# One completion semaphore for all the key, value and log-forget stores issued from the GpSimd queue

A Trainium2 kernel in raw Bass, reviewed for correctness before it was run.

## The reference

~~~python
import math
import jax, jax.numpy as jnp
from jax import lax
import numpy as np
D_MODEL = 1024
BATCH = 1
SEQ = 1024
DEPTH = 1
DEC_BATCH = 1
DEC_SEQ = 64
PAST_LEN = 2048
CHUNK = 64
HEAD_DIM = 64
SWA_HEADS = 8
SWA_KV_HEADS = 2
SWA_GROUP = SWA_HEADS // SWA_KV_HEADS
WINDOW = 128
WIN_CHUNKS = WINDOW // CHUNK
BAND = (WIN_CHUNKS + 1) * CHUNK
FOX_HEADS = 8
FOX_BLOCK = 128
N_BUCKETS = 32
MAX_DISTANCE = 128
D_FF = -(-8 * D_MODEL // (3 * 256)) * 256
EPS = 1e-6
NEG = -1e30
SCALE = HEAD_DIM ** -0.5
FORGET_BIAS = 3.0
QA_W = SWA_HEADS * HEAD_DIM
KVA_W = SWA_KV_HEADS * HEAD_DIM
FOX_W = FOX_HEADS * HEAD_DIM
F_OFF = QA_W + 2 * KVA_W + 3 * FOX_W
N_IN = F_OFF + FOX_HEADS + 2 * D_MODEL
kernel_name = 'hybrid_swa_sink_fox_stream_step'
def rmsnorm(x, g):
    xf = x.astype(jnp.float32)
    xf = xf * lax.rsqrt(jnp.mean(xf * xf, axis=-1, keepdims=True) + EPS)
    return (xf * g.astype(jnp.float32)).astype(x.dtype)
def t5_bucket(rel):
    half = N_BUCKETS // 2
    max_exact = half // 2
    ret = jnp.where(rel > 0, half, 0)
    n = jnp.abs(rel)
    nf = jnp.maximum(n, 1).astype(jnp.float32)
    large = max_exact + (jnp.log(nf / max_exact) / math.log(MAX_DISTANCE / max_exact)
                         * (half - max_exact)).astype(jnp.int32)
    large = jnp.minimum(large, half - 1)
    return ret + jnp.where(n < max_exact, n, large)
def t5_bias(rel_table, rel):
    b = rel_table[t5_bucket(rel)].astype(jnp.float32)
    b = b.reshape(rel.shape[0], rel.shape[1], SWA_KV_HEADS, SWA_GROUP)
    return jnp.transpose(b, (2, 3, 0, 1))
def in_proj(h, w_in, b_in):
    B, T, _ = h.shape
    z = jnp.einsum('btd,dn->btn', h, w_in) + b_in
    splits = [QA_W, QA_W + KVA_W, QA_W + 2 * KVA_W, QA_W + 2 * KVA_W + FOX_W,
              QA_W + 2 * KVA_W + 2 * FOX_W, F_OFF, F_OFF + FOX_HEADS, F_OFF + FOX_HEADS + D_MODEL]
    qa, ka, va, qb, kb, vb, fl, ga, gb = jnp.split(z, splits, axis=-1)
    qa = qa.reshape(B, T, SWA_KV_HEADS, SWA_GROUP, HEAD_DIM)
    ka = ka.reshape(B, T, SWA_KV_HEADS, HEAD_DIM)
    va = va.reshape(B, T, SWA_KV_HEADS, HEAD_DIM)
    qb = qb.reshape(B, T, FOX_HEADS, HEAD_DIM)
    kb = kb.reshape(B, T, FOX_HEADS, HEAD_DIM)
    vb = vb.reshape(B, T, FOX_HEADS, HEAD_DIM)
    lf = jax.nn.log_sigmoid(fl.astype(jnp.float32))
    return qa, ka, va, qb, kb, vb, lf, ga, gb
def sink_attention(q, k, v, bias, mask, sink):
    s = jnp.einsum('nqkgd,nskd->nkgqs', q, k).astype(jnp.float32) * SCALE + bias
    s = jnp.where(mask, s, NEG)
    sk = sink.astype(jnp.float32).reshape(SWA_KV_HEADS, SWA_GROUP)[None, :, :, None, None]
    m = jnp.maximum(jnp.max(s, axis=-1, keepdims=True), sk)
    p = jnp.exp(s - m)
    p = p / (jnp.sum(p, axis=-1, keepdims=True) + jnp.exp(sk - m))
    return jnp.einsum('nkgqs,nskd->nqkgd', p.astype(v.dtype), v)
def fox_attend(q, k, v, cq, ck, q_pos, k_pos):
    s = jnp.einsum('bqhd,bshd->bhqs', q, k).astype(jnp.float32) * SCALE
    s = s + jnp.transpose(cq, (0, 2, 1))[..., :, None] - jnp.transpose(ck, (0, 2, 1))[..., None, :]
    s = jnp.where(k_pos[None, :] <= q_pos[:, None], s, NEG)
    p = jax.nn.softmax(s, axis=-1)
    return jnp.einsum('bhqs,bshd->bqhd', p.astype(v.dtype), v)
def merge_and_ffn(x, ya, yb, ga, gb, w_oa, w_ob, w_out, g_ffn, w_gu, w_down):
    ya_d = jnp.einsum('bte,ed->btd', ya, w_oa)
    yb_d = jnp.einsum('bte,ed->btd', yb, w_ob)
    merged = jax.nn.sigmoid(ga) * ya_d + jax.nn.sigmoid(gb) * yb_d
    x = x + jnp.einsum('btd,de->bte', merged, w_out)
    h = rmsnorm(x, g_ffn)
    a, u = jnp.split(jnp.einsum('btd,df->btf', h, w_gu), 2, axis=-1)
    return x + jnp.einsum('btf,fd->btd', jax.nn.silu(a) * u, w_down)
def layer_prompt(x, g_mix, w_in, b_in, rel_table, sink, w_oa, w_ob, w_out, g_ffn, w_gu, w_down):
    B, T, _ = x.shape
    nC = T // CHUNK
    h = rmsnorm(x, g_mix)
    qa, ka, va, qb, kb, vb, lf, ga, gb = in_proj(h, w_in, b_in)
    q = qa.reshape(B * nC, CHUNK, SWA_KV_HEADS, SWA_GROUP, HEAD_DIM)
    pad = ((0, 0), (WIN_CHUNKS * CHUNK, 0), (0, 0), (0, 0))
    kp = jnp.pad(ka, pad).reshape(B, nC + WIN_CHUNKS, CHUNK, SWA_KV_HEADS, HEAD_DIM)
    vp = jnp.pad(va, pad).reshape(B, nC + WIN_CHUNKS, CHUNK, SWA_KV_HEADS, HEAD_DIM)
    kband = jnp.concatenate([kp[:, i:i + nC] for i in range(WIN_CHUNKS + 1)], axis=2)
    vband = jnp.concatenate([vp[:, i:i + nC] for i in range(WIN_CHUNKS + 1)], axis=2)
    kband = kband.reshape(B * nC, BAND, SWA_KV_HEADS, HEAD_DIM)
    vband = vband.reshape(B * nC, BAND, SWA_KV_HEADS, HEAD_DIM)
    j = jnp.arange(BAND, dtype=jnp.int32)
    i = jnp.arange(CHUNK, dtype=jnp.int32)
    bias = t5_bias(rel_table, (j[None, :] - WIN_CHUNKS * CHUNK) - i[:, None])
    kvalid = (jnp.arange(nC, dtype=jnp.int32)[:, None] * CHUNK + j[None, :] - WIN_CHUNKS * CHUNK) >= 0
    mask = jnp.broadcast_to(kvalid[None], (B, nC, BAND)).reshape(B * nC, 1, 1, 1, BAND)
    ya = sink_attention(q, kband, vband, bias, mask, sink).reshape(B, T, QA_W)
    c = jnp.cumsum(lf, axis=1)
    k_pos = jnp.arange(T, dtype=jnp.int32)
    def fox_block(bi):
        start = bi * FOX_BLOCK
        qs = lax.dynamic_slice_in_dim(qb, start, FOX_BLOCK, axis=1)
        cq = lax.dynamic_slice_in_dim(c, start, FOX_BLOCK, axis=1)
        q_pos = start + jnp.arange(FOX_BLOCK, dtype=jnp.int32)
        return fox_attend(qs, kb, vb, cq, c, q_pos, k_pos)
    yb = lax.map(fox_block, jnp.arange(T // FOX_BLOCK, dtype=jnp.int32))
    yb = jnp.transpose(yb, (1, 0, 2, 3, 4)).reshape(B, T, FOX_W)
    x = merge_and_ffn(x, ya, yb, ga, gb, w_oa, w_ob, w_out, g_ffn, w_gu, w_down)
    state = (ka[:, T - WINDOW:], va[:, T - WINDOW:], kb, vb, lf.astype(x.dtype))
    return x, state
def layer_sample(x, ck_a, cv_a, ck_b, cv_b, clf_b, g_mix, w_in, b_in, rel_table, sink,
                 w_oa, w_ob, w_out, g_ffn, w_gu, w_down):
    Bd, Tn, _ = x.shape
    h = rmsnorm(x, g_mix)
    qa, ka, va, qb, kb, vb, lf, ga, gb = in_proj(h, w_in, b_in)
    q_pos = PAST_LEN + jnp.arange(Tn, dtype=jnp.int32)
    ka_all = jnp.concatenate([ck_a, ka], axis=1)
    va_all = jnp.concatenate([cv_a, va], axis=1)
    ka_pos = jnp.concatenate([PAST_LEN - WINDOW + jnp.arange(WINDOW, dtype=jnp.int32), q_pos])
    bias = t5_bias(rel_table, ka_pos[None, :] - q_pos[:, None])
    qc = q_pos // CHUNK
    kc = ka_pos // CHUNK
    mask = ((kc[None, :] <= qc[:, None]) & (kc[None, :] >= qc[:, None] - WIN_CHUNKS))[None, None, None]
    ya = sink_attention(qa, ka_all, va_all, bias, mask, sink).reshape(Bd, Tn, QA_W)
    kb_all = jnp.concatenate([ck_b, kb], axis=1)
    vb_all = jnp.concatenate([cv_b, vb], axis=1)
    c = jnp.cumsum(jnp.concatenate([clf_b.astype(jnp.float32), lf], axis=1), axis=1)
    kb_pos = jnp.arange(PAST_LEN + Tn, dtype=jnp.int32)
    yb = fox_attend(qb, kb_all, vb_all, c[:, PAST_LEN:], c, q_pos, kb_pos).reshape(Bd, Tn, FOX_W)
    x = merge_and_ffn(x, ya, yb, ga, gb, w_oa, w_ob, w_out, g_ffn, w_gu, w_down)
    state = (ka_all[:, Tn:], va_all[:, Tn:], kb, vb, lf.astype(x.dtype))
    return x, state
def setup_inputs(seed: int = 0) -> dict:
    key = jax.random.key(seed)
    ks = jax.random.split(key, 20)
    f32 = jnp.float32
    def nrm(k, shape, scale):
        return jax.random.normal(k, shape, f32) * scale
    x_prompt = nrm(ks[0], (BATCH, SEQ, D_MODEL), 1.0)
    x_sample = nrm(ks[1], (DEC_BATCH, DEC_SEQ, D_MODEL), 1.0)
    cache_swa_k = nrm(ks[2], (DEPTH, DEC_BATCH, WINDOW, SWA_KV_HEADS, HEAD_DIM), 1.0)
    cache_swa_v = nrm(ks[3], (DEPTH, DEC_BATCH, WINDOW, SWA_KV_HEADS, HEAD_DIM), 1.0)
    cache_fox_k = nrm(ks[4], (DEPTH, DEC_BATCH, PAST_LEN, FOX_HEADS, HEAD_DIM), 1.0)
    cache_fox_v = nrm(ks[5], (DEPTH, DEC_BATCH, PAST_LEN, FOX_HEADS, HEAD_DIM), 1.0)
    cache_fox_logf = jax.nn.log_sigmoid(FORGET_BIAS + nrm(ks[6], (DEPTH, DEC_BATCH, PAST_LEN, FOX_HEADS), 0.3))
    g_mix = 1.0 + nrm(ks[7], (DEPTH, D_MODEL), 0.02)
    w_in = nrm(ks[8], (DEPTH, D_MODEL, N_IN), D_MODEL ** -0.5)
    w_in = w_in.at[:, :, F_OFF:F_OFF + FOX_HEADS].multiply(0.1)
    b_in = nrm(ks[9], (DEPTH, N_IN), 0.02).at[:, F_OFF:F_OFF + FOX_HEADS].add(FORGET_BIAS)
    rel_bias = nrm(ks[10], (N_BUCKETS, SWA_HEADS), 0.1)
    sinks = nrm(ks[11], (DEPTH, SWA_HEADS), 0.5)
    w_oa = nrm(ks[12], (DEPTH, QA_W, D_MODEL), QA_W ** -0.5)
    w_ob = nrm(ks[13], (DEPTH, FOX_W, D_MODEL), FOX_W ** -0.5)
    w_out = nrm(ks[14], (DEPTH, D_MODEL, D_MODEL), D_MODEL ** -0.5)
    g_ffn = 1.0 + nrm(ks[15], (DEPTH, D_MODEL), 0.02)
    w_gu = nrm(ks[16], (DEPTH, D_MODEL, 2 * D_FF), D_MODEL ** -0.5)
    w_down = nrm(ks[17], (DEPTH, D_FF, D_MODEL), D_FF ** -0.5)
    g_final = 1.0 + nrm(ks[18], (D_MODEL,), 0.02)
    return {'x_prompt': x_prompt, 'x_sample': x_sample,
            'cache_swa_k': cache_swa_k, 'cache_swa_v': cache_swa_v,
            'cache_fox_k': cache_fox_k, 'cache_fox_v': cache_fox_v, 'cache_fox_logf': cache_fox_logf,
            'g_mix': g_mix, 'w_in': w_in, 'b_in': b_in, 'rel_bias': rel_bias, 'sinks': sinks,
            'w_oa': w_oa, 'w_ob': w_ob, 'w_out': w_out, 'g_ffn': g_ffn, 'w_gu': w_gu,
            'w_down': w_down, 'g_final': g_final}
def reference(x_prompt, x_sample, cache_swa_k, cache_swa_v, cache_fox_k, cache_fox_v, cache_fox_logf,
              g_mix, w_in, b_in, rel_bias, sinks, w_oa, w_ob, w_out, g_ffn, w_gu, w_down, g_final):
    xp = x_prompt
    xs = x_sample
    p_ak, p_av, p_bk, p_bv, p_lf = [], [], [], [], []
    s_ak, s_av, s_bk, s_bv, s_lf = [], [], [], [], []
    for l in range(DEPTH):
        xp, (ak, av, bk, bv, lf) = layer_prompt(
            xp, g_mix[l], w_in[l], b_in[l], rel_bias, sinks[l],
            w_oa[l], w_ob[l], w_out[l], g_ffn[l], w_gu[l], w_down[l])
        p_ak.append(ak); p_av.append(av); p_bk.append(bk); p_bv.append(bv); p_lf.append(lf)
        xs, (ak, av, bk, bv, lf) = layer_sample(
            xs, cache_swa_k[l], cache_swa_v[l], cache_fox_k[l], cache_fox_v[l], cache_fox_logf[l],
            g_mix[l], w_in[l], b_in[l], rel_bias, sinks[l],
            w_oa[l], w_ob[l], w_out[l], g_ffn[l], w_gu[l], w_down[l])
        s_ak.append(ak); s_av.append(av); s_bk.append(bk); s_bv.append(bv); s_lf.append(lf)
    y_prompt = rmsnorm(xp, g_final)
    y_sample = rmsnorm(xs, g_final)
    return (y_prompt, y_sample,
            jnp.stack(p_ak), jnp.stack(p_av), jnp.stack(p_bk), jnp.stack(p_bv), jnp.stack(p_lf),
            jnp.stack(s_ak), jnp.stack(s_av), jnp.stack(s_bk), jnp.stack(s_bv), jnp.stack(s_lf))
_drawn_inputs = setup_inputs
def setup_inputs(seed=0):
    import zlib
    import numpy as np
    out = dict(_drawn_inputs(seed))
    spreads = {}
    factors = {'cache_fox_logf': 64.0,
     'g_mix': 2.847,
     'rel_bias': 8.0,
     'sinks': 64.0,
     'g_ffn': 3.899,
     'g_final': 8.402}
    for name, (base, spread) in spreads.items():
        noise = np.random.default_rng([zlib.crc32(name.encode()), seed]).standard_normal(out[name].shape)
        drawn = base * np.exp(spread * noise) if base else spread * noise
        out[name] = __import__('jax').numpy.asarray(drawn.astype(out[name].dtype))
    for name, factor in factors.items():
        out[name] = (out[name] * factor).astype(out[name].dtype)
    return out
~~~

## The kernel before

This version passed the check below.

Parts that the change does not touch are left out, as marked.

~~~python
from contextlib import ExitStack
import concourse.bass as bass
from concourse import mybir
F32 = mybir.dt.float32
F32R = mybir.dt.float32r
ALU = mybir.AluOpType
ACT = mybir.ActivationFunctionType
AX_X = mybir.AxisListType.X
P = 128
D = 1024
KD = D // P
SEQ, DEC, PAST = 1024, 64, 2048
T = SEQ + DEC
NPT = SEQ // P
NT = NPT + 1
HD = 64
CHUNK, WINDOW = 64, 128
FF = 2816
NFF = FF // P
EPS = 1e-6
NEG = -1e30
LOWEST = -3e38
SCALE = HD ** -0.5
N_BUCKETS, MAX_DISTANCE = 32, 128
QA, KA, VA, QB, KB, VB = 0, 4, 5, 6, 10, 14
NZ = 18
F_OFF = NZ * P
GATE_A = F_OFF + 8
GATE_B = GATE_A + D
N_IN = GATE_B + D
THIRDS = [(0, 384), (384, 768), (768, T)]
GROUPS = [(0, 4, 0, 512, [(0, 512)]), (4, 5, 512, 576, [(0, 288), (288, 576)])]
NG = 576
REL = 384
CH_B = 0
CH_G = [NZ, NZ + 98]
OFF_C, OFF_D, OFF_E, OFF_F, PER_GROUP = 0, 24, 32, 76, 98
# ... lines 38 to 56 left out
def build_program(nc, x_prompt, x_sample, cache_swa_k, cache_swa_v, cache_fox_k, cache_fox_v, cache_fox_logf,
# ... lines 58 to 72 left out
    clf = cache_fox_logf.rearrange("l b (t p) h -> p (l b t) h", p=P)
    pk_fox = p_fox_k.rearrange("l b (t p) h d -> p (l b t) (h d)", p=P)
    pv_fox = p_fox_v.rearrange("l b (t p) h d -> p (l b t) (h d)", p=P)
    sk_fox = s_fox_k.rearrange("l b s h d -> (l b s) (h d)")
    sv_fox = s_fox_v.rearrange("l b s h d -> (l b s) (h d)")
    plf = p_fox_logf.rearrange("l b (t p) h -> p (l b t) h", p=P)
    slf = s_fox_logf.rearrange("l b s h -> (l b s) h")
    pk_swa = p_swa_k.rearrange("l b s h d -> (l b s) (h d)")
    pv_swa = p_swa_v.rearrange("l b s h d -> (l b s) (h d)")
    sk_swa = s_swa_k.rearrange("l b s h d -> (l b s) (h d)")
    sv_swa = s_swa_v.rearrange("l b s h d -> (l b s) (h d)")
    yp = y_prompt.rearrange("a (t p) d -> (a t) p d", p=P)
    ys = y_sample.rearrange("a s d -> (a s) d")
    h_save = nc.dram_tensor("h_save", [2, P, KD, T], F32, kind="Internal").ap()
    negc_d = nc.dram_tensor("negc_d", [8, T + PAST], F32, kind="Internal").ap()
    relrow_d = nc.dram_tensor("relrow_d", [8, REL], F32, kind="Internal").ap()
    with ExitStack() as ctx:
# ... lines 90 to 125 left out
        ROW = T * 4
# ... lines 127 to 142 left out
        bias_rev = place("bias_rev", [P, 8, 256], at=Z0 + 16 * ROW)
        sprob = place("sprob", [P, 2, PAST + DEC], at=R0)
        o_tok = place("o_tok", [P, 2, P], at=R0 + 16896)
        negc_p = place("negc_p", [P, 2, SEQ], at=R0 + 17920)
        negc_g = place("negc_g", [P, 2, SEQ], at=R0 + 26112)
        negc_s = place("negc_s", [DEC, 2, PAST + DEC], at=R0 + 34304)
        kc_raw = place("kc_raw", [P, PAST // P, P], at=R0 + 51200)
        vc = place("vc", [P, PAST // P, P], at=R0 + 59392)
        probT = place("probT", [P, 2, T], at=Z0 + KA * ROW)
        bias_cur = place("bias_cur", [P, 4, 256], at=R0 + 26112)
        qa_cur = place("qa_cur", [P, 2, T], at=R0 + 51200)
        ka_dup = place("ka_dup", [P, 2, T + WINDOW], at=R0 + 67584)
        va_tok = place("va_tok", [P, NT + 1, P], at=R0 + 77312)
        ka_cur = place("ka_cur", [P, T + WINDOW], at=R0 + 82432)
        va_cur = place("va_cur", [P, NT + 1, HD], at=R0 + 87296)
        ka_out = place("ka_out", [P, 2, P], at=R0 + 89856 + 0)
        ck_sb = place("ck_sb", [P, P], at=R0 + 90880)
        qb_cur = place("qb_cur", [P, T], at=R0 + 67584)
        kb_cur = place("kb_cur", [P, T], at=R0 + 71936)
        kb_tok = place("kb_tok", [P, NT, P], at=R0 + 76288)
        vb_tok = place("vb_tok", [P, NT, P], at=R0 + 80896)
        kcT = place("kcT", [P, PAST], at=R0 + 85504)
        vb_cur = place("vb_cur", [P, T], at=R0)
# ... lines 166 to 187 left out
        ps = ctx.enter_context(nc.psum_tensor("ps", [P, 8, 512], F32))
        sems = {}
        def sem(name):
            if name not in sems:
                sems[name] = ctx.enter_context(nc.semaphore(name))
# ... lines 193 to 198 left out
        N_SMALL = 11
# ... lines 200 to 204 left out
        for g in range(2):
            for t in range(NT):
                for e in range(2):
                    R = rows_of(t)
                    lo, hi = 64 * e, 64 * e + 64
                    if t < NPT:
                        a, b, c0 = (P * (t - 1), P * (t + 1), 0) if t else (0, P, P)
                        v = [va_cur[:, j, :] for j in range(max(t - 1, 0), t + 1)]
                    else:
                        a, b, c0 = SEQ, T + WINDOW, 0
                        v = [va_cur[:, NPT, :], va_cur[0:DEC, NPT + 1, :]]
                    w = b - a
                    swa_units.append(dict(
# ... lines 218 to 222 left out
        for t in range(NT):
            for e in range(2):
                R = rows_of(t)
                lo, hi = 64 * e, 64 * e + 64
                if t < NPT:
                    parts = [(0, P * t, negc_p[:, e, 0:P * t])] if t else []
                    parts.append((P * t, P, negc_g[:, e, P * t:P * t + P]))
                    pieces = [dict(w=P * (t + 1), keys=kb_cur[lo:hi, 0:P * (t + 1)], parts=parts)]
                    v = [vb_tok[:, j, lo:hi] for j in range(t + 1)]
                else:
                    pieces = [dict(w=1024, keys=kcT[lo:hi, c:c + 1024], parts=[(0, 1024, negc_s[:, e, c:c + 1024])])
                              for c in (0, 1024)]
                    pieces.append(dict(w=DEC, keys=kb_cur[lo:hi, SEQ:T], parts=[(0, DEC, negc_s[:, e, PAST:PAST + DEC])]))
                    v = [vc[:, j, lo:hi] for j in range(PAST // P)] + [vb_tok[0:DEC, NPT, lo:hi]]
                fox_units.append(dict(rows=R, q=qb_cur[lo:hi, P * t:P * t + R], v=v, e=e, t=t, g=0, first=LOWEST,
                                      pieces=pieces))
        SWA, FOX = Attention(swa_units), Attention(fox_units)
        fox_stage = []
        for n in range(4):
            for dst, src in ((vb_tok, vb_cur), (kb_tok, kb_cur)):
                if n < 3:
                    ts = [t for t in range(4 * n, min(4 * n + 4, NT))]
# ... lines 245 to 247 left out
        N_DVE_STAGE = sum(g[0] == "dve" for g in fox_stage)
        N_ACT_STAGE = len(fox_stage) - N_DVE_STAGE
# ... lines 250 to 253 left out
        def _(sp):
# ... lines 255 to 262 left out
            def cols8(view, slot, c0):
                r = v8(w_raw, slot)
                return [(r[:, 4 * h:4 * h + 4, :], view[:, 4 * h:4 * h + 4, bass.ds(c0, P)]) for h in range(2)]
            def rows2(view, slot, k0, c0):
                r = v2(w_raw, slot)
                return [(r[:, h:h + 1, :], view[:, bass.ds(k0 + h, 1), c0:c0 + 512]) for h in range(2)]
            def cols_ab(slot, j):
                r = v8(w_raw, slot)
                return [(r[:, 0:4, :], w_oa_v[:, :, bass.ds(P * j, P)]), (r[:, 4:8, :], w_ob_v[:, :, bass.ds(P * j, P)])]
            def load_x(t):
                if t >= 2:
                    sp.wait_ge(sem("a_xn_ready"), t - 1)
                src = xp[t] if t < NPT else xs_d
                sp.dma_start(xa[0:rows_of(t), t % 2, :], src).then_inc(sem(f"xa_landed{t % 2}"), 16)
            load_x(0)
# ... lines 278 to 300 left out
            def load_pair(it, first):
# ... lines 302 to 305 left out
                else:
                    sp.wait_ge(sem("x_part_done"), (it - 1) * FOX.n_parts + fox_units[2 * NPT]["part0"])
                    hold()
                sp.dma_start(negc_p[:, 0, :], negc_d[bass.ds(2 * it, 1), 0:SEQ].broadcast_to([P, SEQ])) \
                    .then_inc(sem("x_negp_landed"), 16)
                sp.dma_start(negc_p[:, 1, :], negc_d[bass.ds(2 * it + 1, 1), 0:SEQ].broadcast_to([P, SEQ])) \
                    .then_inc(sem("x_negp_landed"), 16)
                if not first:
                    sp.wait_ge(sem("x_stage_pe"), (it - 1) * len(fox_stage) + len(fox_stage))
                    hold()
                sp.dma_start(kc_raw[:, :, :], ck_fox[:, :, bass.ds(P * it, P)]).then_inc(sem("x_kc_landed"), 16)
                if not first:
                    sp.wait_ge(sem("x_part_done"), (it - 1) * FOX.n_parts + FOX.n_parts)
                    hold()
                for e in range(2):
                    sp.dma_start(negc_s[:, e, :],
                                 negc_d[bass.ds(2 * it + e, 1), SEQ:T + PAST].broadcast_to([DEC, PAST + DEC])) \
                        .then_inc(sem("x_negs_landed"), 16)
                if not first:
                    sp.wait_ge(sem("x_o_ready"), (it - 1) * FOX.n_units + FOX.n_units)
                    hold()
                sp.dma_start(vc[:, :, :], cv_fox[:, :, bass.ds(P * it, P)]).then_inc(sem("x_vc_landed"), 16)
            load_pair(0, True)
            with sp.Fori(1, 4) as it:
                load_pair(it, False)
            for g, (t0, nt, tok0, ntok, _) in enumerate(GROUPS):
                b = CH_G[g]
                if g == 0:
                    sp.wait_ge(sem("x_ot_evac"), 4 * FOX.n_tiles)
                    sp.wait_ge(sem("x_tok_stored"), 16 * 4 * 4)
                    sp.dma_start(gffn_row[:, :], g_ffn.broadcast_to([P, D])).then_inc(sem("grow_landed"), 16)
                    sp.dma_start(gfin_row[:, :], g_final.rearrange("(a d) -> a d", a=1).broadcast_to([P, D])) \
                        .then_inc(sem("grow_landed"), 16)
                else:
                    chunk_c(g, b, 0, 0, 0)
                    chunk_c(g, b + 1, 1, 1, 0)
                    sp.wait_ge(sem("f0_evac"), 2 * GROUPS[0][1])
                    sp.wait_ge(sem("y_ready0"), GROUPS[0][1])
                for half in range(2):
                    for k in range(2):
                        dst = (hg_hi, hg_lo)[half]
                        sp.dma_start(dst[:, 4 * k:4 * k + 4, 0:ntok].bitcast(F32),
                                     h_save[half, :, 4 * k:4 * k + 4, tok0:tok0 + ntok]).then_inc(sem(f"hg_landed{g}"), 16)
                chunk_c(g, b + 2, 0, 2, 0)
                for kind in range(3):
# ... lines 351 to 355 left out
                for t in range(nt):
                    src = xp[t0 + t] if t0 + t < NPT else xs_d
                    sp.dma_start(x1[0:rows_of(t0 + t), t, :], src).then_inc(sem(f"x1_landed{g}"), 16)
                for half in range(2):
                    with sp.Fori(0, 2) as i:
                        for q in range(2):
                            load_chunk(b + OFF_D + 4 * half + 2 * i + q, q, rows2(w_out_v, q, 4 * i + 2 * q, 512 * half))
                with sp.Fori(0, NFF) as f:
                    for q in range(2):
                        load_chunk(b + OFF_E + 2 * f + q, q, cols8(w_gu_v, q, FF * q + P * f))
                for half in range(2):
                    n0 = b + OFF_F + 11 * half
                    with sp.Fori(0, 5) as i:
                        for q in range(2):
                            load_chunk(n0 + 2 * i + q, (half + q) % 2, rows2(w_down_v, (half + q) % 2, 4 * i + 2 * q, 512 * half))
                    load_chunk(n0 + 10, half, rows2(w_down_v, half, 20, 512 * half))
            sp.wait_ge(sem("small_stored"), 16 * 8)
            sp.wait_ge(sem("x_tok_stored"), 16 * 4 * 4)
            for g, (_, nt, _, _, _) in enumerate(GROUPS):
                for parity in range(2):
                    sp.wait_ge(sem(f"y_stored{g}{parity}"), 16 * ((nt + 1 - parity) // 2))
        @block.gpsimd
        def _(pool):
            nc.gpsimd.memset(ident[:, :], 0.0).then_inc(sem("pool_fill"), 1)
            nc.gpsimd.memset(anti[:, :], 0.0).then_inc(sem("pool_fill"), 1)
            nc.gpsimd.memset(causal[:, :], 0.0).then_inc(sem("pool_fill"), 1)
            pool.wait_ge(sem("pool_fill"), 3)
            nc.gpsimd.affine_select(out=ident[:, :], in_=ident[:, :], compare_op=ALU.not_equal, fill=1.0, base=0,
                                    pattern=[[-1, P]], channel_multiplier=1).then_inc(consts_made, 1)
            nc.gpsimd.affine_select(out=anti[:, :], in_=anti[:, :], compare_op=ALU.not_equal, fill=1.0, base=1 - P,
                                    pattern=[[1, P]], channel_multiplier=1).then_inc(consts_made, 1)
            nc.gpsimd.affine_select(out=causal[:, :], in_=causal[:, :], compare_op=ALU.is_ge, fill=NEG, base=0,
                                    pattern=[[-1, P]], channel_multiplier=1).then_inc(consts_made, 1)
            rb = b_in.rearrange("l n -> (l n)")
            pool.dma_start(bin_rows[0:NZ, :], rb[0:F_OFF].rearrange("(a b) -> a b", b=P)).then_inc(small_landed, 16)
            pool.dma_start(bin_rows[NZ:34, :], rb[GATE_A:N_IN].rearrange("(a b) -> a b", b=P)).then_inc(small_landed, 16)
            pool.dma_start(bf_rows[:, :], b_in[:, F_OFF:GATE_A].broadcast_to([P, 8])).then_inc(small_landed, 16)
            pool.dma_start(sink_rows[:, :], sinks.broadcast_to([P, 8])).then_inc(small_landed, 16)
            pool.dma_start(wf_raw[:, :, :], w_in_v[:, :, F_OFF:GATE_A]).then_inc(small_landed, 16)
            pool.dma_start(onehot_sb[:, :], onehot).then_inc(small_landed, 16)
            pool.dma_start(relb_sb[:, :], rel_bias).then_inc(small_landed, 16)
            pool.dma_start(clf_sb[:, :, :], clf).then_inc(small_landed, 16)
            pool.dma_start(sk_swa[0:WINDOW - DEC, :], ck_swa[DEC:WINDOW, :]).then_inc(sem("small_stored"), 16)
            pool.dma_start(sv_swa[0:WINDOW - DEC, :], cv_swa[DEC:WINDOW, :]).then_inc(sem("small_stored"), 16)
            pool.wait_ge(sem("relrow_ready"), 1)
            pool.dma_start(relrow_d, relrow[:, :]).then_inc(sem("relrow_saved"), 16)
            pool.wait_ge(sem("relrow_saved"), 16)
            for h in range(8):
                pool.dma_start(bias_rev[:, h, :], bass.AP(relrow_d.tensor, h * REL, [[1, P], [1, 256]])) \
                    .then_inc(sem("bias_rev_landed"), 16)
            pool.wait_ge(sem("lf_ready"), 1)
            lf_v = lf[:, :].rearrange("p (t h) -> p t h", h=8)
            pool.dma_start(plf, lf_v[:, 0:NPT, :]).then_inc(sem("small_stored"), 16)
            pool.dma_start(slf, lf_v[0:DEC, NPT, :]).then_inc(sem("small_stored"), 16)
            pool.wait_ge(sem("negc_ready"), 2)
            pool.dma_start(negc_d, neglf[:, :]).then_inc(sem("x_negc_saved"), 16)
            pool.wait_ge(sem("x_negc_saved"), 16)
            pool.wait_ge(sem("h_saved"), 32)
            pool.wait_ge(w_used, NZ)
            pool.dma_start(ck_sb[:, :], ck_swa).then_inc(sem("swa_cache_landed"), 16)
            pool.dma_start(va_tok[:, NPT, :], cv_swa).then_inc(sem("swa_cache_landed"), 16)
            pool.wait_ge(sem("s_prep_evac"), 3)
            pool.dma_start(pk_swa, ka_out[:, 0, :]).then_inc(sem("small_stored"), 16)
            pool.dma_start(sk_swa[WINDOW - DEC:WINDOW, :], ka_out[0:DEC, 1, :]).then_inc(sem("small_stored"), 16)
            pool.dma_start(pv_swa, va_tok[:, NPT - 1, :]).then_inc(sem("small_stored"), 16)
            pool.dma_start(sv_swa[WINDOW - DEC:WINDOW, :], va_tok[0:DEC, NPT + 1, :]).then_inc(sem("small_stored"), 16)
            pool.wait_ge(sem("small_stored"), 16 * 8)
            mask8 = causal[:, :].unsqueeze(1).broadcast_to([P, NPT, P])
            with pool.Fori(0, 4) as it:
                pool.wait_ge(sem("x_negp_landed"), 32 * it + 32)
                for e in range(2):
                    nc.gpsimd.tensor_tensor(negc_g[:, e, :].rearrange("p (t s) -> p t s", t=NPT),
                                            negc_p[:, e, :].rearrange("p (t s) -> p t s", t=NPT), mask8, ALU.add) \
                        .then_inc(sem("x_masked"), 1)
                pool.wait_ge(sem("x_negs_landed"), 32 * it + 32)
                for e in range(2):
                    nc.gpsimd.tensor_tensor(negc_s[:, e, PAST:PAST + DEC], negc_s[:, e, PAST:PAST + DEC],
                                            causal[0:DEC, 0:DEC], ALU.add).then_inc(sem("x_masked"), 1)
                pool.wait_ge(sem("x_stage_dve"), it * N_DVE_STAGE + N_DVE_STAGE)
                pool.dma_start(pk_fox[:, :, bass.ds(P * it, P)], kb_tok[:, 0:NPT, :]).then_inc(sem("x_tok_stored"), 16)
                pool.dma_start(sk_fox[:, bass.ds(P * it, P)], kb_tok[0:DEC, NPT, :]).then_inc(sem("x_tok_stored"), 16)
                pool.dma_start(pv_fox[:, :, bass.ds(P * it, P)], vb_tok[:, 0:NPT, :]).then_inc(sem("x_tok_stored"), 16)
                pool.dma_start(sv_fox[:, bass.ds(P * it, P)], vb_tok[0:DEC, NPT, :]).then_inc(sem("x_tok_stored"), 16)
            for g, (t0, nt, _, _, _) in enumerate(GROUPS):
                for t in range(nt):
                    pool.wait_ge(sem(f"y_ready{g}"), t + 1)
                    dst = yp[t0 + t] if t0 + t < NPT else ys
                    pool.dma_start(dst, yn[0:rows_of(t0 + t), t % 2, :]).then_inc(sem(f"y_stored{g}{t % 2}"), 16)
        @block.scalar
        def _(a):
            def split_hi(n, slot):
                m = (n - slot) // 2 if isinstance(n, int) else None
                a.wait_ge(w_landed[slot], 32 * (m + 1) if m is not None else 16 * (n - slot) + 32)
                if not isinstance(n, int) or n >= 2:
                    a.wait_ge(w_used, n - 1)
                nc.scalar.copy(w_hi[:, slot, :], w_raw[:, slot, :]).then_inc(w_hi_done, 1)
            def norm_square(x_ap, junk, R, tag, t):
                nc.scalar.activation(junk, x_ap, ACT.Square, accum_out=stat[0:R, t % 8, 0:1]) \
# ... lines 454 to 463 left out
            def square_a(t):
                R = rows_of(t)
# ... lines 466 to 483 left out
            def z_evac(n, slot):
                a.wait_ge(w_used, n + 1)
                for s, (c0, c1) in enumerate(THIRDS):
                    nc.scalar.activation(zT[:, bass.ds(n, 1), c0:c1] if not isinstance(n, int) else zT[:, n, c0:c1],
                                         ps[:, 3 * slot + s, 0:c1 - c0], ACT.Identity,
                                         bias=bin_cols[:, bass.ds(n, 1)] if not isinstance(n, int) else bin_cols[:, n:n + 1]) \
                        .then_inc(sem("z_evac"), 1)
            split_hi(1, 1)
# ... lines 492 to 500 left out
            def attention(plan, tag, it, sink):
                U = plan.units
# ... lines 503 to 533 left out
            with a.Fori(0, 2) as it:
                for g in range(2):
                    nc.scalar.mul(qa_cur[:, g, :], zT[:, bass.ds(2 * it + g, 1), :], SCALE).then_inc(sem("s_q_staged"), 1)
                attention(SWA, "s", it, True)
            with a.Fori(0, 4) as it:
                nc.scalar.mul(qb_cur[:, :], zT[:, bass.ds(QB + it, 1), :], SCALE).then_inc(sem("x_q_staged"), 1)
                k = 0
                for n, (who, (dst,), src) in enumerate(fox_stage):
                    if who == "act":
                        a.wait_ge(sem("x_stage_pe"), it * len(fox_stage) + n + 1)
                        nc.scalar.copy(dst, ps[:, 4 + n % 4, :]).then_inc(sem("x_stage_act"), 1)
                attention(FOX, "x", it, False)
            for g, (t0, nt, tok0, ntok, slices) in enumerate(GROUPS):
                b = CH_G[g]
                a.wait_ge(sem("x_ot_evac"), 4 * FOX.n_tiles)
                a.wait_ge(sem("x_tok_stored"), 16 * 4 * 4)
                if g == 1:
                    a.wait_ge(sem("f0_evac"), 2 * GROUPS[0][1])
                for k in range(KD):
                    blk = QA + k if k < 4 else QB + k - 4
                    nc.scalar.copy(ab_hi[:, k, 0:ntok], zT[:, blk, tok0:tok0 + ntok]).then_inc(sem(f"ab_hi{g}"), 1)
                def gate(j, which, out):
                    n = (18 if which == 0 else 26) + j
                    bcol = bin_cols[:, bass.ds(n, 1)] if not isinstance(n, int) else bin_cols[:, n:n + 1]
                    for s, (c0, c1) in enumerate(slices):
                        nc.scalar.activation(out[:, c0:c1], ps[:, 2 * (2 * which) + s, 0:c1 - c0], ACT.Sigmoid, bias=bcol) \
                            .then_inc(sem(f"gate{g}"), 1)
                def merged_hi(j):
                    a.wait_ge(sem(f"c{g}_sum"), j + 1)
                    dst = mg_hi[:, bass.ds(j, 1), 0:ntok] if not isinstance(j, int) else mg_hi[:, j, 0:ntok]
                    nc.scalar.copy(dst, tmp_b[:, 0:ntok]).then_inc(sem(f"c{g}_hi"), 1)
                def c_block(j, n, slot, first):
# ... lines 566 to 585 left out
                def square_d(t):
                    R = rows_of(t0 + t)
# ... lines 588 to 613 left out
                def act_hi(m, kt, par, first):
                    if not first:
                        a.wait_ge(w_used, b + OFF_F + m - 1)
                    src = act[:, bass.ds(kt, 2), 0:ntok] if not isinstance(kt, int) else act[:, kt:kt + 2, 0:ntok]
                    nc.scalar.copy(as_hi[:, par, :, 0:ntok], src).then_inc(sem(f"f{g}_ahi"), 1)
                a.wait_ge(sem(f"e{g}_act"), len(slices) * NFF)
# ... lines 620 to 632 left out
                def square_y(t):
                    R = rows_of(t0 + t)
# ... lines 635 to 644 left out
        def _(v):
# ... lines 646 to 670 left out
            for t in range(NT):
                R = rows_of(t)
# ... lines 673 to 687 left out
            lg = logit[:, :].rearrange("p (t h) -> p t h", h=8)
            nc.vector.tensor_tensor(lg[:, 0:NPT, :], ps[:, 6, 0:NPT * 8].rearrange("p (t h) -> p t h", h=8),
                                    bf_rows[:, :].unsqueeze(1).broadcast_to([P, NPT, 8]), ALU.add).then_inc(sem("lf_step"), 1)
            nc.vector.tensor_tensor(lg[0:DEC, NPT, :], ps[0:DEC, 6, NPT * 8:NT * 8], bf_rows[0:DEC, :], ALU.add) \
                .then_inc(sem("lf_step"), 1)
            v.wait_ge(sem("lf_step"), 2)
# ... lines 694 to 708 left out
            for n in range(7):
# ... lines 710 to 714 left out
                else:
                    c0, w = SEQ + PAST, DEC
                nc.vector.tensor_scalar(neglf[:, c0:c0 + w], ps[0:8, 6 + n % 2, 0:w], -1.0, None, ALU.mult) \
                    .then_inc(sem("turn_lf_dve"), 1)
            v.wait_ge(sem("turn_lf_dve"), 7)
            for c0, c1 in ((0, SEQ), (SEQ, SEQ + PAST + DEC)):
                nc.vector.tensor_tensor_scan(neglf[:, c0:c1], one[0:8, :].broadcast_to([8, c1 - c0]), neglf[:, c0:c1],
                                             0.0, ALU.mult, ALU.add).then_inc(sem("scan"), 1)
            v.wait_ge(sem("scan"), 2)
            nc.vector.tensor_copy(rinv[0:8, 0:1], neglf[:, SEQ + PAST + DEC - 1:]).then_inc(sem("negc_ready"), 1)
            v.wait_ge(sem("negc_ready"), 1)
            nc.vector.tensor_scalar(neglf[:, SEQ:], neglf[:, SEQ:], rinv[0:8, 0:1], None, ALU.subtract) \
# ... lines 727 to 731 left out
            v.wait_ge(sem("bias_evac"), 4)
            nc.vector.memset(bias[0:CHUNK, :, WINDOW + CHUNK:256], NEG).then_inc(sem("bias_evac"), 1)
            nc.vector.memset(bias[CHUNK:P, :, 0:CHUNK], NEG).then_inc(sem("bias_evac"), 1)
            with v.Fori(1, NZ // 2) as i:
# ... lines 736 to 741 left out
            for kv in range(2):
                for half in range(2):
                    src = zT[64 * kv:64 * kv + 64, KA, :]
                    nc.vector.tensor_copy(ka_dup[64 * half:64 * half + 64, kv, 0:SEQ], src[:, 0:SEQ]).then_inc(sem("dup"), 1)
                    nc.vector.tensor_copy(ka_dup[64 * half:64 * half + 64, kv, SEQ + WINDOW:], src[:, SEQ:T]).then_inc(sem("dup"), 1)
            for q in range(2):
                v.wait_ge(sem("s_prep_pe"), q + 1)
                nc.vector.tensor_copy(va_tok[:, 4 * q:4 * q + 4, :], ps[:, 4 + q, :].rearrange("p (t c) -> p t c", t=4)) \
                    .then_inc(sem("s_prep_evac"), 1)
            v.wait_ge(sem("s_prep_pe"), 3)
            nc.vector.tensor_copy(va_tok[0:DEC, NPT + 1, :], ps[0:DEC, 6, 0:P])
            nc.vector.tensor_copy(ka_out[0:DEC, 1, :], ps[0:DEC, 6, P:2 * P])
            nc.vector.tensor_copy(ka_out[:, 0, :], ps[:, 6, 2 * P:3 * P]).then_inc(sem("s_prep_evac"), 1)
            v.wait_ge(sem("s_prep_pe"), 4)
            for kv in range(2):
                for half in range(2):
                    nc.vector.tensor_copy(ka_dup[64 * half:64 * half + 64, kv, SEQ:SEQ + WINDOW],
                                          ps[64 * kv:64 * kv + 64, 7, 0:P]).then_inc(sem("dup"), 1)
            v.wait_ge(sem("dup"), 12)
# ... lines 761 to 763 left out
            def attention(plan, tag, it, sink, dst_block):
                U = plan.units
# ... lines 766 to 801 left out
                def turn_back(u):
                    R, tl = u["rows"], u["n"] // 2
                    v.wait_ge(sem(f"{tag}_ot_ready"), it * plan.n_tiles + tl + 1)
                    nc.vector.tensor_copy(zT[:, bass.ds(dst_block(it, u["g"]), 1), P * u["t"]:P * u["t"] + R], ps[:, 7, 0:R]) \
                        .then_inc(sem(f"{tag}_ot_evac"), 1)
                scores(U[0])
# ... lines 808 to 811 left out
                    if n >= 1:
                        normalise(U[n - 1])
                    if n >= 2 and (n - 2) % 2 == 1:
                        turn_back(U[n - 2])
                normalise(U[-1])
                turn_back(U[-1])
            with v.Fori(0, 2) as it:
                nc.vector.tensor_copy(ka_cur[:, :], ka_dup[:, bass.ds(it, 1), :]).then_inc(sem("s_staged"), 1)
                nc.vector.tensor_copy(va_cur[:, 0:NT, :], va_tok[:, 0:NT, bass.ds(HD * it, HD)]).then_inc(sem("s_staged"), 1)
                nc.vector.tensor_copy(va_cur[0:DEC, NT, :], va_tok[0:DEC, NT, bass.ds(HD * it, HD)]).then_inc(sem("s_staged"), 1)
                nc.vector.tensor_copy(bias_cur[:, :, :], bias[:, bass.ds(4 * it, 4), :]).then_inc(sem("s_staged"), 1)
                nc.vector.tensor_copy(sink_cur[:, :], sink_rows[:, bass.ds(4 * it, 4)]).then_inc(sem("s_staged"), 1)
                v.wait_ge(sem("s_staged"), 5 * it + 5)
                v.wait_ge(small_landed, 16 * 8)
                attention(SWA, "s", it, True, lambda i, g: 2 * i + g)
            v.wait_ge(sem("small_stored"), 16 * 8)
            with v.Fori(0, 4) as it:
                nc.vector.tensor_copy(vb_cur[:, :], zT[:, bass.ds(VB + it, 1), :]).then_inc(sem("x_staged"), 1)
                nc.vector.tensor_copy(kb_cur[:, :], zT[:, bass.ds(KB + it, 1), :]).then_inc(sem("x_staged"), 1)
                v.wait_ge(sem("x_tok_stored"), 64 * it)
                for n, (who, (dst,), src) in enumerate(fox_stage):
                    if who == "dve":
                        R = dst.shape[0]
                        v.wait_ge(sem("x_stage_pe"), it * len(fox_stage) + n + 1)
                        nc.vector.tensor_copy(dst, ps[0:R, 4 + n % 4, 0:len(src) * P].rearrange("p (t c) -> p t c", t=len(src))) \
                            .then_inc(sem("x_stage_dve"), 1)
                v.wait_ge(sem("x_masked"), 4 * it + 4)
                attention(FOX, "x", it, False, lambda i, g: QB + i)
            for g, (t0, nt, tok0, ntok, slices) in enumerate(GROUPS):
                b = CH_G[g]
                ns = len(slices)
                for k in range(KD):
                    blk = QA + k if k < 4 else QB + k - 4
                    v.wait_ge(sem(f"ab_hi{g}"), k + 1)
                    nc.vector.tensor_tensor(ab_lo[:, k, 0:ntok], zT[:, blk, tok0:tok0 + ntok], ab_hi[:, k, 0:ntok].bitcast(F32),
# ... lines 847 to 851 left out
                def finish_block(j, n):
# ... lines 853 to 858 left out
                    v.wait_ge(sem(f"c{g}_hi"), j + 1)
                    js = bass.ds(j, 1)
                    nc.vector.tensor_tensor(mg_lo[:, js, 0:ntok], tmp_b[:, 0:ntok], mg_hi[:, js, 0:ntok].bitcast(F32),
                                            ALU.subtract).then_inc(sem(f"c{g}_lo"), 1)
# ... lines 863 to 876 left out
                def residual(half, done, name):
                    v.wait_ge(w_used, done)
                    for t in range(nt):
                        R = rows_of(t0 + t)
# ... lines 881 to 894 left out
                for t in range(nt):
                    R = rows_of(t0 + t)
# ... lines 897 to 900 left out
                def finish_ff(f, n, par):
                    v.wait_ge(w_used, n + 2)
                    v.wait_ge(sem(f"e{g}_silu"), ns * (f + 1))
                    for s, (c0, c1) in enumerate(slices):
                        dst = act[:, bass.ds(f, 1), c0:c1]
                        nc.vector.tensor_tensor(dst, ps[:, 4 * par + 2 + s, 0:c1 - c0], silu[:, par, c0:c1], ALU.mult) \
                            .then_inc(sem(f"e{g}_act"), 1)
# ... lines 908 to 921 left out
                def act_lo(m, kt, par):
                    v.wait_ge(sem(f"f{g}_ahi"), m + 1)
                    nc.vector.tensor_tensor(as_lo[:, par, :, 0:ntok], act[:, bass.ds(kt, 2), 0:ntok],
                                            as_hi[:, par, :, 0:ntok].bitcast(F32), ALU.subtract).then_inc(sem(f"f{g}_alo"), 1)
                v.wait_ge(sem(f"e{g}_act"), ns * NFF)
# ... lines 927 to 940 left out
                for t in range(nt):
                    R = rows_of(t0 + t)
# ... lines 943 to 946 left out
        def _(pe):
# ... lines 948 to 978 left out
            for t in range(NT):
                R = rows_of(t)
# ... lines 981 to 995 left out
            groups += [[lf[:, 8 * (4 * n + j):8 * (4 * n + j) + 8] for j in range(4)] for n in range(2)]
            groups += [[lf[0:DEC, 8 * NPT:8 * NT]]]
            for n, tiles in enumerate(groups):
                if n >= 2:
                    pe.wait_ge(sem("turn_lf_dve"), n - 1)
                for j, src in enumerate(tiles):
                    R = src.shape[0]
# ... lines 1003 to 1020 left out
            pe.wait_ge(sem("bias_evac"), 4)
            nc.tensor.transpose(ps[0:DEC, 6, 0:P], zT[:, VA, SEQ:T], ident[:, :])
            nc.tensor.transpose(ps[0:DEC, 6, P:2 * P], zT[:, KA, SEQ:T], ident[:, :])
            nc.tensor.transpose(ps[:, 6, 2 * P:3 * P], zT[:, KA, SEQ - P:SEQ], ident[:, :]).then_inc(sem("s_prep_pe"), 1)
            pe.wait_ge(sem("swa_cache_landed"), 32)
            nc.tensor.transpose(ps[:, 7, 0:P], ck_sb[:, :], ident[:, :]).then_inc(sem("s_prep_pe"), 1)
            def attention(plan, tag, it):
                U = plan.units
# ... lines 1029 to 1047 left out
                def turn(u):
                    n, R, nb = u["n"], u["rows"], len(u["v"])
                    pe.wait_ge(sem(f"{tag}_p_ready"), it * plan.n_units + n + 1)
                    for g in range(u["groups"]):
# ... lines 1052 to 1055 left out
                        for j, blk in enumerate(range(g * u["per_bank"], min((g + 1) * u["per_bank"], nb))):
                            K = u["v"][blk].shape[0]
# ... lines 1058 to 1060 left out
                def outputs(u):
                    n, R, nb = u["n"], u["rows"], len(u["v"])
                    pe.wait_ge(sem(f"{tag}_pt_evac"), it * plan.n_groups + u["group1"])
                    if n >= 1:
                        pe.wait_ge(sem(f"{tag}_o_evac"), it * plan.n_units + n)
                    if tag == "x" and u["t"] == NPT and u["e"] == 0:
                        pe.wait_ge(sem("x_vc_landed"), 16 * it + 16)
                    hold()
                    for blk, val in enumerate(u["v"]):
                        K = val.shape[0]
# ... lines 1071 to 1113 left out
            for g, (t0, nt, tok0, ntok, slices) in enumerate(GROUPS):
# ... lines 1115 to 1141 left out
                def token_products(slot, half, first, last_k, l_hi, l_lo, k_of):
                    hi, lo = v2(w_hi, slot), v2(w_lo, slot)
                    for q in range(2):
                        for t in range(nt):
                            R = rows_of(t0 + t)
# ... lines 1147 to 1191 left out
_INS = ['x_prompt', 'x_sample', 'cache_swa_k', 'cache_swa_v', 'cache_fox_k', 'cache_fox_v', 'cache_fox_logf',
        'g_mix', 'w_in', 'b_in', 'rel_bias', 'sinks', 'w_oa', 'w_ob', 'w_out', 'g_ffn', 'w_gu', 'w_down', 'g_final']
_OUTS = [(1, 1024, 1024), (1, 64, 1024), (1, 1, 128, 2, 64), (1, 1, 128, 2, 64), (1, 1, 1024, 8, 64), (1, 1, 1024, 8, 64),
# ... lines 1195 to 1202 left out
def kernel(**inputs):
# ... lines 1204 to 1209 left out
    for name in _INS:
        a = _np.ascontiguousarray(inputs[name])
        arrays[f"in_{name}_dram"] = a
        args.append(nc.dram_tensor(f"in_{name}_dram", a.shape, _mybir.dt.from_np(a.dtype), kind="ExternalInput").ap())
    arrays["in_onehot_dram"] = bucket_onehot()
    args.append(nc.dram_tensor("in_onehot_dram", (N_BUCKETS, REL), _mybir.dt.float32, kind="ExternalInput").ap())
    for i, shape in enumerate(_OUTS):
        args.append(nc.dram_tensor(f"out_{i}_dram", shape, _mybir.dt.float32, kind="ExternalOutput").ap())
# ... lines 1218 to 1221 left out
~~~

## The change

The stores of the SWA state, the log-forget state and the per-pair FOX keys and values were counted on two semaphores, `small_stored` and `x_tok_stored`. Both sets are issued from the GpSimd queue, and the FOX stores begin only after the small ones have drained. The change counts them all on one semaphore, `kv_stored`, and shifts each wait on the FOX stores by the 8 small stores that precede them. This frees a semaphore and lets the final drain of these stores on the sync engine be a single wait.

~~~diff
--- before.py
+++ after.py
@@ -331,9 +331,9 @@
             for g, (t0, nt, tok0, ntok, _) in enumerate(GROUPS):
                 b = CH_G[g]
                 if g == 0:
                     sp.wait_ge(sem("x_ot_evac"), 4 * FOX.n_tiles)
-                    sp.wait_ge(sem("x_tok_stored"), 16 * 4 * 4)
+                    sp.wait_ge(sem("kv_stored"), 16 * (8 + 4 * 4))
                     sp.dma_start(gffn_row[:, :], g_ffn.broadcast_to([P, D])).then_inc(sem("grow_landed"), 16)
                     sp.dma_start(gfin_row[:, :], g_final.rearrange("(a d) -> a d", a=1).broadcast_to([P, D])) \
                         .then_inc(sem("grow_landed"), 16)
                 else:
@@ -368,10 +368,9 @@
                     with sp.Fori(0, 5) as i:
                         for q in range(2):
                             load_chunk(n0 + 2 * i + q, (half + q) % 2, rows2(w_down_v, (half + q) % 2, 4 * i + 2 * q, 512 * half))
                     load_chunk(n0 + 10, half, rows2(w_down_v, half, 20, 512 * half))
-            sp.wait_ge(sem("small_stored"), 16 * 8)
-            sp.wait_ge(sem("x_tok_stored"), 16 * 4 * 4)
+            sp.wait_ge(sem("kv_stored"), 16 * (8 + 4 * 4))
             for g, (_, nt, _, _, _) in enumerate(GROUPS):
                 for parity in range(2):
                     sp.wait_ge(sem(f"y_stored{g}{parity}"), 16 * ((nt + 1 - parity) // 2))
         @block.gpsimd
@@ -394,33 +393,33 @@
             pool.dma_start(wf_raw[:, :, :], w_in_v[:, :, F_OFF:GATE_A]).then_inc(small_landed, 16)
             pool.dma_start(onehot_sb[:, :], onehot).then_inc(small_landed, 16)
             pool.dma_start(relb_sb[:, :], rel_bias).then_inc(small_landed, 16)
             pool.dma_start(clf_sb[:, :, :], clf).then_inc(small_landed, 16)
-            pool.dma_start(sk_swa[0:WINDOW - DEC, :], ck_swa[DEC:WINDOW, :]).then_inc(sem("small_stored"), 16)
-            pool.dma_start(sv_swa[0:WINDOW - DEC, :], cv_swa[DEC:WINDOW, :]).then_inc(sem("small_stored"), 16)
+            pool.dma_start(sk_swa[0:WINDOW - DEC, :], ck_swa[DEC:WINDOW, :]).then_inc(sem("kv_stored"), 16)
+            pool.dma_start(sv_swa[0:WINDOW - DEC, :], cv_swa[DEC:WINDOW, :]).then_inc(sem("kv_stored"), 16)
             pool.wait_ge(sem("relrow_ready"), 1)
             pool.dma_start(relrow_d, relrow[:, :]).then_inc(sem("relrow_saved"), 16)
             pool.wait_ge(sem("relrow_saved"), 16)
             for h in range(8):
                 pool.dma_start(bias_rev[:, h, :], bass.AP(relrow_d.tensor, h * REL, [[1, P], [1, 256]])) \
                     .then_inc(sem("bias_rev_landed"), 16)
             pool.wait_ge(sem("lf_ready"), 1)
             lf_v = lf[:, :].rearrange("p (t h) -> p t h", h=8)
-            pool.dma_start(plf, lf_v[:, 0:NPT, :]).then_inc(sem("small_stored"), 16)
-            pool.dma_start(slf, lf_v[0:DEC, NPT, :]).then_inc(sem("small_stored"), 16)
+            pool.dma_start(plf, lf_v[:, 0:NPT, :]).then_inc(sem("kv_stored"), 16)
+            pool.dma_start(slf, lf_v[0:DEC, NPT, :]).then_inc(sem("kv_stored"), 16)
             pool.wait_ge(sem("negc_ready"), 2)
             pool.dma_start(negc_d, neglf[:, :]).then_inc(sem("x_negc_saved"), 16)
             pool.wait_ge(sem("x_negc_saved"), 16)
             pool.wait_ge(sem("h_saved"), 32)
             pool.wait_ge(w_used, NZ)
             pool.dma_start(ck_sb[:, :], ck_swa).then_inc(sem("swa_cache_landed"), 16)
             pool.dma_start(va_tok[:, NPT, :], cv_swa).then_inc(sem("swa_cache_landed"), 16)
             pool.wait_ge(sem("s_prep_evac"), 3)
-            pool.dma_start(pk_swa, ka_out[:, 0, :]).then_inc(sem("small_stored"), 16)
-            pool.dma_start(sk_swa[WINDOW - DEC:WINDOW, :], ka_out[0:DEC, 1, :]).then_inc(sem("small_stored"), 16)
-            pool.dma_start(pv_swa, va_tok[:, NPT - 1, :]).then_inc(sem("small_stored"), 16)
-            pool.dma_start(sv_swa[WINDOW - DEC:WINDOW, :], va_tok[0:DEC, NPT + 1, :]).then_inc(sem("small_stored"), 16)
-            pool.wait_ge(sem("small_stored"), 16 * 8)
+            pool.dma_start(pk_swa, ka_out[:, 0, :]).then_inc(sem("kv_stored"), 16)
+            pool.dma_start(sk_swa[WINDOW - DEC:WINDOW, :], ka_out[0:DEC, 1, :]).then_inc(sem("kv_stored"), 16)
+            pool.dma_start(pv_swa, va_tok[:, NPT - 1, :]).then_inc(sem("kv_stored"), 16)
+            pool.dma_start(sv_swa[WINDOW - DEC:WINDOW, :], va_tok[0:DEC, NPT + 1, :]).then_inc(sem("kv_stored"), 16)
+            pool.wait_ge(sem("kv_stored"), 16 * 8)
             mask8 = causal[:, :].unsqueeze(1).broadcast_to([P, NPT, P])
             with pool.Fori(0, 4) as it:
                 pool.wait_ge(sem("x_negp_landed"), 32 * it + 32)
                 for e in range(2):
@@ -431,12 +430,12 @@
                 for e in range(2):
                     nc.gpsimd.tensor_tensor(negc_s[:, e, PAST:PAST + DEC], negc_s[:, e, PAST:PAST + DEC],
                                             causal[0:DEC, 0:DEC], ALU.add).then_inc(sem("x_masked"), 1)
                 pool.wait_ge(sem("x_stage_dve"), it * N_DVE_STAGE + N_DVE_STAGE)
-                pool.dma_start(pk_fox[:, :, bass.ds(P * it, P)], kb_tok[:, 0:NPT, :]).then_inc(sem("x_tok_stored"), 16)
-                pool.dma_start(sk_fox[:, bass.ds(P * it, P)], kb_tok[0:DEC, NPT, :]).then_inc(sem("x_tok_stored"), 16)
-                pool.dma_start(pv_fox[:, :, bass.ds(P * it, P)], vb_tok[:, 0:NPT, :]).then_inc(sem("x_tok_stored"), 16)
-                pool.dma_start(sv_fox[:, bass.ds(P * it, P)], vb_tok[0:DEC, NPT, :]).then_inc(sem("x_tok_stored"), 16)
+                pool.dma_start(pk_fox[:, :, bass.ds(P * it, P)], kb_tok[:, 0:NPT, :]).then_inc(sem("kv_stored"), 16)
+                pool.dma_start(sk_fox[:, bass.ds(P * it, P)], kb_tok[0:DEC, NPT, :]).then_inc(sem("kv_stored"), 16)
+                pool.dma_start(pv_fox[:, :, bass.ds(P * it, P)], vb_tok[:, 0:NPT, :]).then_inc(sem("kv_stored"), 16)
+                pool.dma_start(sv_fox[:, bass.ds(P * it, P)], vb_tok[0:DEC, NPT, :]).then_inc(sem("kv_stored"), 16)
             for g, (t0, nt, _, _, _) in enumerate(GROUPS):
                 for t in range(nt):
                     pool.wait_ge(sem(f"y_ready{g}"), t + 1)
                     dst = yp[t0 + t] if t0 + t < NPT else ys
@@ -545,9 +544,9 @@
                 attention(FOX, "x", it, False)
             for g, (t0, nt, tok0, ntok, slices) in enumerate(GROUPS):
                 b = CH_G[g]
                 a.wait_ge(sem("x_ot_evac"), 4 * FOX.n_tiles)
-                a.wait_ge(sem("x_tok_stored"), 16 * 4 * 4)
+                a.wait_ge(sem("kv_stored"), 16 * (8 + 4 * 4))
                 if g == 1:
                     a.wait_ge(sem("f0_evac"), 2 * GROUPS[0][1])
                 for k in range(KD):
                     blk = QA + k if k < 4 else QB + k - 4
@@ -823,13 +822,13 @@
                 nc.vector.tensor_copy(sink_cur[:, :], sink_rows[:, bass.ds(4 * it, 4)]).then_inc(sem("s_staged"), 1)
                 v.wait_ge(sem("s_staged"), 5 * it + 5)
                 v.wait_ge(small_landed, 16 * 8)
                 attention(SWA, "s", it, True, lambda i, g: 2 * i + g)
-            v.wait_ge(sem("small_stored"), 16 * 8)
+            v.wait_ge(sem("kv_stored"), 16 * 8)
             with v.Fori(0, 4) as it:
                 nc.vector.tensor_copy(vb_cur[:, :], zT[:, bass.ds(VB + it, 1), :]).then_inc(sem("x_staged"), 1)
                 nc.vector.tensor_copy(kb_cur[:, :], zT[:, bass.ds(KB + it, 1), :]).then_inc(sem("x_staged"), 1)
-                v.wait_ge(sem("x_tok_stored"), 64 * it)
+                v.wait_ge(sem("kv_stored"), 16 * 8 + 64 * it)
                 for n, (who, (dst,), src) in enumerate(fox_stage):
                     if who == "dve":
                         R = dst.shape[0]
                         v.wait_ge(sem("x_stage_pe"), it * len(fox_stage) + n + 1)
~~~

## The check

The check is the build for the chip, then a run in the instruction-level simulator with its race detector on. The run must end, and the outputs must be finite and agree with the reference within bounds. The ways it can end:

A. it passes
B. a data race: two accesses to the same memory (SBUF, PSUM or DRAM) that nothing orders, a PSUM bank conflict among them
C. a semaphore race: a wait that different increments can meet, or an increment or clear that is not ordered with a wait and can change what the wait sees
D. deadlock or hang: instructions wait on each other for ever, whether the build finds the cycle, the simulator stops, or the run times out
E. NaN or inf turns up in an output or on the way
F. wrong values: finite, but they differ from the reference by more than the check allows
G. a read of memory that was never written or still holds another tile's data, or an access out of bounds
H. the build refuses the kernel: no space, an operand or instruction that the hardware rules do not allow, or a check of the builder such as low-precision accumulation
I. the chip stops the program with an error

## The review, before the run

The change moves no data and alters no address. What it can break is the meaning of each wait value, so the review is a count of increments against waits.

**Increments.** Eight small stores signal `kv_stored`: two cache shifts (`sk_swa[0:WINDOW - DEC, :]` and its `sv_swa` twin), `plf`, `slf`, and the four after `s_prep_evac`. That makes 8 × 16 = 128. The `pool.Fori(0, 4)` loop adds four stores per trip, 64 each, so the running totals are 192, 256, 320 and 384. All are issued by `pool`, so no second engine feeds the semaphore.

**The main danger.** The Trainium skill's page "DMA: Bandwidth & Descriptors" says that two DMAs in flight on one semaphore can fill each other's count. A threshold is therefore sound only if no later store can have been issued while an earlier counted one is outstanding. Each threshold in turn:

- 128 on Pool: `pool.wait_ge(sem("kv_stored"), 16 * 8)` stands before the loop. Only eight stores have been issued by then, so 128 means all eight. Every FOX store follows this wait in Pool's program order.
- 128 on Vector, both before its FOX loop and at `it = 0` in `16 * 8 + 64 * it`: the first FOX store waits for `x_stage_dve` at `N_DVE_STAGE`. Vector raises that only after both of these waits. No FOX increment can help to meet them.
- 192, 256 and 320 on Vector at `it = 1, 2, 3`: stores of trip `it` wait for `it * N_DVE_STAGE + N_DVE_STAGE`. Vector reaches that only by staging trip `it`, which follows its wait for the stores of trip `it - 1`. The counted stores are then the only ones issued, so the value is exact.
- 384 on Sync (before `gffn_row`, and at the end) and on Scalar (before `ab_hi`): `16 * (8 + 4 * 4)` is the grand total. It can be met only when every store has landed, and nothing increments afterwards.

**Buffers reused behind these waits.**
- `kb_tok` and `vb_tok` are rewritten by Vector staging in the next trip. The shifted wait still covers all four reads of the previous trip.
- `ka_out` and `va_tok` are sources of small stores and lie in the region the FOX pair reuses. Vector's 128 before its loop, and Pool's 128 before its masking, still cover them.
- The overlays at the start of the merge phase wait for 384. This is at least as strong as the old 256 on `x_tok_stored`.

**Deadlock.** Vector's 128 needs stores that depend on `lf_ready` and `s_prep_evac`. Vector and PE supply those before the SWA attention, as before. Pool's loop needs `x_negp_landed`, `x_negs_landed` and `x_stage_dve`, none of which gained a dependence on later stores. Forgetting the offset on the loop wait would have let Vector overwrite buffers early, but the offset is present. No 384 wait exceeds the total.

**Builder.** `16 * 8 + 64 * it` is an integer plus a loop expression, a form already used in `VB + it`. `x_negp_landed` is already incremented both outside and inside a loop, so that pattern has a precedent. The semaphore count falls by one.

**Leftover names.** Every visible use of `small_stored` and `x_tok_stored` is replaced: nine on Pool, one on Vector and one on Sync for the former; four on Pool, two on Sync, one on Scalar and one on Vector for the latter. A remaining wait in an omitted line would create a semaphore that nobody raises and hang. Nothing shown suggests one, since the DMA reads and reuse points are all on the engines already converted.

**Unchanged.** Numerics, PSUM banks, shapes and initialisation are the same as in the version that passed.

**Least trust.** The wait `v.wait_ge(sem("kv_stored"), 16 * 8 + 64 * it)` depends on Pool not issuing trip `it` stores early. The `x_stage_dve` wait closes that.

Chances: A 93%, B 1.5%, C 2%, D 2%, E 0.2%, F 0.5%, G 0.3%, H 0.4%, I 0.1%.

Forecast: A

## The result

The version passed the check.

## Which parts matter

Each of these was run through the same check:

- the change without its part at lines 372 to 399 (from `sp.wait_ge(sem("small_stored"), 16 * 8)`) of the kernel before: deadlocked ("DeadlockException: Deadlock detected! / simulate(): machine quiescent with 6 timeline(s) still parked — deadlock: /   core 0 I-10275: parked on SemWait { wait: SyncWait { sync_type: semaphore, id: 223, ant_name: Some("x_staged"), wait_mode: sem_ge_reg, wait_value: None, wait_reg: Some("PE_tmp_6502") }, receive_overhead_ns: 12 }")
- the change without its part at lines 408 to 409 (from `pool.dma_start(plf, lf_v[:, 0:NPT, :]).then_inc(sem("small_stored"), 1`) of the kernel before: deadlocked ("DeadlockException: Deadlock detected! / simulate(): machine quiescent with 6 timeline(s) still parked — deadlock: /   core 0 I-10274: parked on SemWait { wait: SyncWait { sync_type: semaphore, id: 222, ant_name: Some("x_staged"), wait_mode: sem_ge_reg, wait_value: None, wait_reg: Some("PE_tmp_6501") }, receive_overhead_ns: 12 }")
- the change without its part at lines 418 to 438 (from `pool.dma_start(pk_swa, ka_out[:, 0, :]).then_inc(sem("small_stored"), `) of the kernel before: deadlocked ("DeadlockException: Deadlock detected! / simulate(): machine quiescent with 6 timeline(s) still parked — deadlock: /   core 0 I-10274: parked on SemWait { wait: SyncWait { sync_type: semaphore, id: 223, ant_name: Some("x_staged"), wait_mode: sem_ge_reg, wait_value: None, wait_reg: Some("PE_tmp_6501") }, receive_overhead_ns: 12 }")

## Why

The change alters no address and no data. What it can break is the meaning of a wait value, so what matters is which stores can have been issued when each wait is evaluated.

**The count.** Eight small stores raise `kv_stored` to 128. Each of the four trips of `pool.Fori(0, 4)` adds four stores of 16, giving 192, 256, 320 and 384. Pool issues all of them.

**The 128 waits.** Pool runs `pool.wait_ge(sem("kv_stored"), 16 * 8)` before its loop, so no FOX store has been issued by then. Vector waits for the same 128 before its own FOX loop. The two waits can be met only if all eight small stores signal the new name, and the three partial runs show this.

- With the two cache shifts left on `small_stored` (and the old waits kept at the end of Sync), `kv_stored` stops at 6 × 16 = 96.
- With `plf` and `slf` left behind, it also stops at 96.
- With lines 418 to 438 left behind, `kv_stored` stops at 64. Pool then waits for 128 on `small_stored`, which gets only 64.

All three deadlocked with a wait on `x_staged` in the message, and its register `PE_tmp_…` points to PE. In code order, Vector's 128 wait stands before its FOX loop, and in the lines shown `x_staged` is raised only inside that loop. Pool's own 128 wait stands before its FOX stores, so those stores cannot make up the missing count. PE therefore waits for Vector, and Vector waits for a total that cannot be reached.

**The wait in Vector's loop.** `v.wait_ge(sem("kv_stored"), 16 * 8 + 64 * it)` asks for 192, 256 and 320 at `it` = 1, 2 and 3, which are all the stores issued through the previous trip. Pool stores trip `it` only after `x_stage_dve` reaches `it * N_DVE_STAGE + N_DVE_STAGE`. Vector reaches that value only by staging trip `it`, after this wait. No later store can stand in for an earlier one, and `kb_tok` and `vb_tok` are not rewritten while their stores still read them.

Without the `16 * 8`, the values would be 64, 128 and 192. At `it` = 1 and 2 the small stores alone would satisfy the wait, and no other wait shown would hold Vector back from tiles that Pool's stores may still read. That slip was not run.

**The 384 waits.** Sync and Scalar wait for `16 * (8 + 4 * 4)`, the grand total. Had the old 256 been kept on the merged semaphore, it would not cover the last trip. Both engines first wait for `x_ot_evac` at `4 * FOX.n_tiles`. By then Vector has passed its `it` = 3 wait for 320, so 256 is already met while the last 64 may be in flight. That slip was not run either.

**What is not settled.** No run left out the offset in Vector's loop or the waits at the start of the merge phase. The partial runs stop before the merge phase, so they say nothing about 384. For those places the support is the count and the pass of the whole change.

## On a chip

The Trainium skill's page "DMA: Bandwidth & Descriptors" warns that DMAs in flight on one semaphore can fill each other's count, and that the semaphore must be 0 at its first DMA use. By the code, every wait here asks for the total of all stores that can have been issued by then, so engine completions may arrive in any order. No run on a chip is shown, so the starting value and the real timing stay open.

## The review in hindsight

The forecast of A was right. The step that decided it was taking each threshold in turn and asking which stores could already have been issued. For the loop wait it found that Vector reaches the needed `x_stage_dve` "only by staging trip `it`, which follows its wait for the stores of trip `it - 1`". That closes the shared-semaphore danger the review named first.

The count "8 × 16 = 128" is borne out by the three partial runs, where 96 or 64 was not enough. On leftover names, the review spelled out the hang from a wait left on an old name. The partial runs also show the mirror case, an increment left on an old name. The review had listed all eight small stores and every renamed use, so its conclusion already covered that case.

The place it trusted least, the loop wait with its offset, was not tested by any partial run. It rests on the code order and on the pass of the whole change.

## What to carry to other kernels

When two completion semaphores are merged, list every increment in issue order with running totals, and check that each wait value is one of these totals and that no later store can have been issued while an earlier counted one is outstanding. A wait that a later store could help to meet does not prove that an earlier one has landed, as the skill page on DMA explains. Move increments and waits together: here two stores left on the old name held the count at 96 against a wait for 128, and the program deadlocked. The wait printed in the message, by its register one on PE, was one step downstream of the short count.
